# A change to a kernel

A Trainium2 kernel in Tile. Each change is traced through the code before it is run; then its result is given, and at the end why.

## The inputs

From the reference program:

~~~python
D_MODEL = 1024
BATCH = 1
SEQ = 256
DEPTH = 2
N_MIXERS = 4
D_FF = 2816
MEM_LEN = 256
X_HEADS = 4
X_HEAD_DIM = 128
X_WIDTH = X_HEADS * X_HEAD_DIM
POOL_WINDOWS = (2, 4, 8, 16)
POOL_GROUPS = len(POOL_WINDOWS)
POOL_GROUP_DIM = D_MODEL // POOL_GROUPS
DIFF_HEAD_DIM = 64
DIFF_HEADS = D_MODEL // (2 * DIFF_HEAD_DIM)
DIFF_QK = DIFF_HEADS * 2 * DIFF_HEAD_DIM
DIFF_V = DIFF_HEADS * 2 * DIFF_HEAD_DIM
Q_BLOCK = 128
MLSTM_HEADS = 4
MLSTM_HEAD_DIM = D_MODEL // MLSTM_HEADS
MLSTM_CONV = 4
MLSTM_CHUNK = 64
GLA_HEADS = 4
GLA_KEY_DIM = D_MODEL // 2 // GLA_HEADS
GLA_VALUE_DIM = D_MODEL // GLA_HEADS
GLA_GATE_RANK = 16
GLA_TAU = 16.0
GLA_CHUNK = 64
NORM_EPS = 1e-6
SUBLN_EPS = 1e-5
POOL_IN = D_MODEL + X_WIDTH
DIFF_IN = 2 * DIFF_QK + DIFF_V + X_WIDTH
MLSTM_IN = 4 * D_MODEL + 2 * MLSTM_HEADS + X_WIDTH
GLA_IN = 2 * GLA_HEADS * GLA_KEY_DIM + 2 * D_MODEL + GLA_GATE_RANK + X_WIDTH
MIX_OUT = D_MODEL + X_WIDTH
DEPTH_2 = 1
HEAD_DIM = 64
MOBA_HEADS = 8
def setup_inputs(seed=0):
    out = dict(first_inputs(seed))
    for name, value in second_inputs(seed + 1).items():
        if name != "x":
            out[name + "_2"] = value
    return out
def setup_inputs(seed=0):
    import zlib
    import numpy as np
    out = dict(_drawn_inputs(seed))
    spreads = {}
    factors = {'mem_norm_g': 6.435,
     'b_ada_2': 3.271,
     'norm_attn_2': 6.142,
     'norm_ffn_2': 6.134,
     'norm_final_2': 2.776}
    for name, (base, spread) in spreads.items():
        noise = np.random.default_rng([zlib.crc32(name.encode()), seed]).standard_normal(out[name].shape)
        drawn = base * np.exp(spread * noise) if base else spread * noise
        out[name] = __import__('jax').numpy.asarray(drawn.astype(out[name].dtype))
    for name, factor in factors.items():
        out[name] = (out[name] * factor).astype(out[name].dtype)
    return out
~~~

## The kernel

This version passes the check below. Parts that the changes do not touch are left out, as marked.

~~~python
import itertools
import math
from contextlib import ExitStack
import concourse.bass as bass
import concourse.tile as tile
from concourse import mybir
from concourse._compat import with_exitstack
F32 = mybir.dt.float32
F32R = mybir.dt.float32r
BF16 = mybir.dt.bfloat16
I32 = mybir.dt.int32
U32 = mybir.dt.uint32
AF = mybir.ActivationFunctionType
OP = mybir.AluOpType
AX = mybir.AxisListType
PSUM = bass.MemoryType.PSUM
P = 128
D = 1024
S = 256
NT = S // P
# ... lines 21 to 36 left out
def pipeline(units, order):
    for tick in range(len(units) + max(d for _, d in order)):
        for s, d in order:
            if s is None:
                yield
                continue
            n = tick - d
            if 0 <= n < len(units) and s < len(units[n]):
                units[n][s]()
        yield
@with_exitstack
def kernel_body(ctx: ExitStack, tc: tile.TileContext, A, LAY, stop=None):
    nc = tc.nc
    ctx.enter_context(tc.manual_schedule())
    V, ACT, G, PE = nc.vector, nc.scalar, nc.gpsimd, nc.tensor
    def pool(name, bufs=1, **kw):
# ... lines 53 to 58 left out
    def ptr():
        return ps.tile([P, 512], F32, name="tr", tag="tr", bufs=2)
    def psm():
        return ps.tile([P, 512], F32, name="sm", tag="sm", bufs=2)
    def small(shape, name, dt=F32, bufs=4):
        return cst.tile(shape, dt, name=name, tag=name, bufs=bufs)
    def row(ap, n=D, eng=None):
# ... lines 66 to 89 left out
    def add_weight(name, lo=0, hi=None):
        for ap, nk, w in list(chunks(name))[lo:hi]:
            items.append((ap, nk, w, None))
# ... lines 93 to 102 left out
    def split_one():
        j = st["split"]
        load_to(j + cfg["raw"])
        _, nk, w, call = items[j][:4]
# ... lines 107 to 110 left out
        else:
# ... lines 112 to 115 left out
            ACT.activation(hi[:, :n], r[:, :n], AF.Copy)
# ... lines 117 to 132 left out
    def split_more(n):
        for _ in range(n):
            split_one()
    def fetch(n):
        got, k = [], 0
        for _ in range(n):
# ... lines 139 to 148 left out
    def mm3(out, a, b, start, stop):
        PE.matmul(out, a[0], b[0], start=start, stop=False)
        PE.matmul(out, a[0], b[1], start=False, stop=False)
        PE.matmul(out, a[1], b[0], start=False, stop=stop)
    def split_evac(dst, src, scale=None, dve=False):
        hi, lo = dst
        if scale is None:
            if dve:
                V.tensor_copy(hi, src)
            else:
                ACT.activation(hi, src, AF.Copy)
            V.tensor_tensor(lo, src, hi.bitcast(F32), op=OP.subtract)
        else:
            if dve:
                V.tensor_scalar(hi, src, scale, None, op0=OP.mult)
            else:
                ACT.activation(hi, src, AF.Copy, scale=scale)
            V.scalar_tensor_tensor(lo, src, scale, hi.bitcast(F32), op0=OP.mult, op1=OP.subtract)
# ... lines 167 to 169 left out
    def proj_row(act, n, before, w=512):
        got = fetch(n)
        out = []
        for t in range(NT):
# ... lines 174 to 176 left out
            out.append(p)
        run_deferred()
        return out
    def proj_col(act, got, ct, out):
        for c, k, kt in got:
            mm3(out, c[:, k, ct * P:(ct + 1) * P], act[:, kt, :], kt == 0, kt == 7)
# ... lines 183 to 194 left out
    def drain(*gens):
        for g in gens:
            for _ in g:
                pass
    def tr(out, in_):
        PE.transpose(out, in_, ident)
    def rsq(out, ss, n, eps):
        m = small([P, 16], "ms")
        w = ss.shape[1]
        V.tensor_scalar(m[:, :w], ss, 1.0 / n, eps, op0=OP.mult, op1=OP.add)
        G.tensor_tensor(out, m[:, :w], mhalf[:, :w], op=OP.pow)
    def sumsq(src, out, scale=1.0):
        ACT.activation(junk[:, :src.shape[1]], src, AF.Square, scale=scale, accum_out=out)
    class Norm:
        deep = False
        def __init__(self, g, eng=None):
            self.g = row(g, eng=eng)
            self.rstd = small([P, NT], "rstd", bufs=3)
            self.ss = small([P, NT, 2], "ssn", bufs=2)
# ... lines 214 to 222 left out
        def T(self, t, h, dst=None):
            xg = self.xg.pop((t, h))
            p = ptr()
            for k in range(4):
                tr(p[:, k * P:(k + 1) * P], xg[:, k * P:(k + 1) * P])
            split_evac((dst or hT)[:, h * 4:h * 4 + 4, t * P:(t + 1) * P], p.rearrange("p (k t) -> p k t", k=4))
        def stats(self, t):
            s1 = small([P, 1], "ss")
            V.tensor_tensor(s1, self.ss[:, t, 0:1], self.ss[:, t, 1:2], op=OP.add)
# ... lines 232 to 237 left out
    class ModNorm:
        deep = True
        def __init__(self, i, g, hh):
# ... lines 241 to 243 left out
            self.ss = small([P, NT, 4], "ssm", bufs=2)
# ... lines 245 to 257 left out
        def stats(self, t):
            hh, ss = self.t[t], self.ss[:, t].rearrange("p (a b) -> p a b", b=2)
            s2, r, c = small([P, 2], "s2"), small([P, 1], "r2"), small([P, 1], "r3")
            V.scalar_tensor_tensor(s2[:, :1], ss[:, 0, :1], EPS, ss[:, 0, 1:], op0=OP.add, op1=OP.add)
# ... lines 262 to 265 left out
            V.tensor_tensor(s2[:, 1:], ss[:, 1, :1], ss[:, 1, 1:], op=OP.add)
            V.scalar_tensor_tensor(c, s2[:, :1], EPS, s2[:, 1:2], op0=OP.mult, op1=OP.add)
# ... lines 268 to 272 left out
            self.keep.append(keep)
        def scaled(self, t, src, c):
            hh = self.t[t]
            V.tensor_scalar(hh[:, :512], src[:, :512], c, None, op0=OP.mult)
            ACT.activation(hh[:, 512:], src[:, 512:], AF.Copy, scale=c)
        def realT(self, t):
            if self.a is None:
                self.a = small([P, 8], "ma", bufs=2)
                V.scalar_tensor_tensor(self.a, self.sc, 1.0, gains[self.i], op0=OP.add, op1=OP.mult)
            fs = []
            for h in range(2):
                p = ptr()
                for k in range(4):
                    tr(p[:, k * P:(k + 1) * P], self.t[t][:, (4 * h + k) * P:(4 * h + k + 1) * P])
                f = cst.tile([P, 512], F32, name="xg", tag="xg", bufs=2)
                for k in range(4):
                    c, q = slice(4 * h + k, 4 * h + k + 1), slice(k * P, (k + 1) * P)
                    if h:
                        ACT.activation(f[:, q], p[:, q], AF.Identity, bias=self.sh[:, c], scale=self.a[:, c])
                    else:
                        V.tensor_scalar(f[:, q], p[:, q], self.a[:, c], self.sh[:, c], op0=OP.mult, op1=OP.add)
                fs.append(f)
            for h, f in enumerate(fs):
# ... lines 296 to 300 left out
    def out_proj(act, K, groups, update, nxt, first=None):
        todo = [first] if first else []
        for h in range(2):
            p = [pmm() for _ in range(NT)]
            k0 = 0
            for gi, n in enumerate(groups):
# ... lines 307 to 327 left out
    def out_proj_k(segs, update, nxt, tail=2, ahead=None):
        p = [[pmm() for _ in range(2)] for _ in range(NT)]
        n = len(segs)
        def mm(t, h, gis, gots):
            for gi in gis:
                act, k0 = segs[gi]
                for c, k, _ in gots[gi][h]:
# ... lines 335 to 349 left out
        for t in range(NT):
            for h in range(2):
                cut = n - 1 if nxt.deep and t and h else n
                mm(t, h, range(n - tail, cut), gots)
                if cut < n:
                    was = dict(cfg)
                    cfg.update(ahead=0)
                    ahead.append(fetch(4))
# ... lines 358 to 367 left out
                if cut < n:
                    ahead.append(fetch(4))
# ... lines 370 to 373 left out
    def half_add(t, h, p):
        s = xt[t][:, h * 512:(h + 1) * 512]
        V.scalar_tensor_tensor(s, p, 0.5, s, op0=OP.mult, op1=OP.add)
    def plain_add(t, h, p):
        s = xt[t][:, h * 512:(h + 1) * 512]
        V.tensor_tensor(s, p, s, op=OP.add)
    def ada_piece(b, r):
# ... lines 381 to 384 left out
        for k in range(2):
# ... lines 386 to 388 left out
            else:
                V.scalar_tensor_tensor(acc, r[:, k], c, acc, op0=OP.mult, op1=OP.add)
        if k0 == 6:
            deferred.append(lambda: ada_sum(blk, acc))
    def ada_sum(blk, acc):
        kind, h = blk // 2, blk % 2
        p = psm()
        if kind in (2, 5):
            PE.matmul(p[0:1, :], ones[:, 0:1], acc, start=True, stop=True)
            gr = st["fp"].tile([1, 512], F32, name="gr", tag="gr", bufs=1)
            ACT.activation(gr, p[0:1, :], AF.Copy)
            nc.scalar.dma_start(gdram[kind // 3:kind // 3 + 1, h * 512:(h + 1) * 512], gr)
        else:
            for c in range(4):
                PE.matmul(p[:, c:c + 1], acc[:, c * P:(c + 1) * P], ones[:, 0:1], start=True, stop=True)
            j = kind * 8 + h * 4
            V.tensor_tensor(mod[:, j:j + 4], p[:, :4], bada[:, j:j + 4], op=OP.add)
    def bcast_rows(dst, rstd):
        p = psm()
        for t in range(NT):
            tr(p[:, t * P:(t + 1) * P], rstd[:, t:t + 1].to_broadcast([P, P]))
        ACT.activation(dst, p[:, :S], AF.Copy)
        return dst[:, None, :].to_broadcast([P, 2, S])
    def ffn(n, nxt, stk):
# ... lines 413 to 420 left out
        def finish(b, g):
            hi, lo = gT[:, 2 * b:2 * b + 2, :]
            ACT.activation(hi, g, AF.Copy)
            late.append(lambda: V.tensor_tensor(lo, g, hi.bitcast(F32), op=OP.subtract))
        s0, g0 = (fp.tile([P, 2, S], F32, name=x, tag=x, bufs=2) for x in ("silu", "gate"))
        for t, p in enumerate(proj_row(hT, 4, n.before)):
            r = n.rstd[:, t:t + 1]
            ACT.activation(s0[:, t], p[:, :256], AF.Silu, scale=r)
            V.scalar_tensor_tensor(g0[:, t], p[:, 256:], r, s0[:, t], op0=OP.mult, op1=OP.mult)
        rbb = bcast_rows(rb, n.rstd)
        for b in range(1, 11):
            s = fp.tile([P, 2, S], F32, name="silu", tag="silu", bufs=2)
            def evac(c0, m, p):
                if c0 == 0:
# ... lines 435 to 438 left out
                    if b == 1:
                        q = ptr().rearrange("p (k t) -> p k t", k=2)
                        for t in range(NT):
                            for k in range(2):
                                tr(q[:, k, t * P:(t + 1) * P], g0[:, t, k * P:(k + 1) * P])
# ... lines 444 to 448 left out
            drain(proj_cols(hT, 4, 4, evac))
        if callable(nxt):
            nxt = nxt(fp)
        if nxt.deep:
            flush()
            drain(out_proj_k([(gT, 2 * i) for i in range(11)], half_add, nxt, 3, nxt.got))
# ... lines 455 to 458 left out
    def mem_units(sp, qT, rstd, kT, v, dst, tags):
        turn = itertools.cycle(tags)
        def make(hp, t):
            e = {}
            def s0():
                p = psm()
                pv = p.rearrange("p (j m) -> p j m", j=2)
                for j in range(2):
                    PE.matmul(pv[:, j], qT[:, 2 * hp + j, t * P:(t + 1) * P], kT[:, 2 * hp + j, :], start=True, stop=True)
                rs = small([P, 1], "xscale", bufs=4)
                V.tensor_scalar(rs, rstd[:, t:t + 1], XS, None, op0=OP.mult)
                mx, nb, sm, rc = (small([P, 2], x, bufs=6) for x in ("mx", "nb", "sum", "rc"))
                V.tensor_reduce(mx, pv, axis=AX.X, op=OP.max)
                V.tensor_scalar(nb, mx, rs, -1.0, op0=OP.mult, op1=OP.mult)
                ee = sp.tile([P, 2, S], F32, name="e", tag=next(turn), bufs=1)
                for j in range(2):
                    ACT.activation(ee[:, j], pv[:, j], AF.Exp, bias=nb[:, j:j + 1], scale=rs, accum_out=sm[:, j:j + 1])
                e["e"], e["s"], e["r"] = ee, sm, rc
            def s1():
                V.reciprocal(e["r"], e["s"])
                for j in range(2):
                    V.tensor_scalar(e["e"][:, j], e["e"][:, j], e["r"][:, j:j + 1], None, op0=OP.mult)
            def s2():
                p = ptr()
                for j in range(2):
                    for m in range(2):
                        i = 2 * j + m
                        tr(p[:, i * P:(i + 1) * P], e["e"][:, j, m * P:(m + 1) * P])
                e["p"] = sp.tile([P, 4, P], F32, name="pt", tag="pt", bufs=2)
                V.tensor_copy(e["p"], p.rearrange("p (i t) -> p i t", i=4))
            def s3():
                p = ptr()
                for j in range(2):
                    for m in range(2):
                        PE.matmul(p[:, j * P:(j + 1) * P], v[:, m, (2 * hp + j) * P:(2 * hp + j + 1) * P], e["p"][:, 2 * j + m, :],
                                  start=m == 0, stop=m == 1)
                split_evac(dst[:, 2 * hp:2 * hp + 2, t * P:(t + 1) * P], p[:, :2 * P].rearrange("p (j t) -> p j t", j=2), dve=True)
            return [s0, s1, s2, s3]
        return [make(hp, t) for hp in range(2) for t in range(NT)]
    def step(*gens):
        for g in gens:
            next(g, None)
# ... lines 501 to 508 left out
    KT, VV = {}, {}
# ... lines 510 to 517 left out
    ada = list(enumerate(chunks("w_ada")))
# ... lines 519 to 538 left out
    for n in range(NE):
        while us < NE and us < AHEAD + -(-(NE - AHEAD) * (n + 1) // last):
            seq.append("u")
            us += 1
        seq.append("v")
    cnt = {"u": 0, "v": 0}
    for x_ in seq:
        n = cnt[x_]
        cnt[x_] += 1
        items.append((A["peer_u"][n], 8, P, None) if x_ == "u" else (A["peer_v"][n], 1, D, None))
# ... lines 549 to 556 left out
    V.tensor_scalar(ident, ident, 0.0, None, op0=OP.is_equal)
# ... lines 558 to 565 left out
    mrstd = small([P, NT], "mrstd", bufs=1)
    mss = small([P, NT, 2], "mss", bufs=1)
    fs = {}
    def mem_T(t, h):
        p = ptr().rearrange("p (k t) -> p k t", k=4)
        for k in range(4):
            tr(p[:, k], mt[t][:, (4 * h + k) * P:(4 * h + k + 1) * P])
        fs[t, h] = mp.tile([P, 4, P], F32, name="xg", tag="xg", bufs=4)
        V.tensor_tensor(fs[t, h], p, cols[:, 81 + 4 * h:85 + 4 * h, None].to_broadcast([P, 4, P]), op=OP.mult)
        hi, lo = mT[:, 4 * h:4 * h + 4, t * P:(t + 1) * P]
        ACT.activation(hi, fs[t, h], AF.Copy)
# ... lines 577 to 579 left out
    for h in range(2):
        lo.pop(0)()
        lo.append(mem_T(1, h))
# ... lines 583 to 585 left out
    p = [pmm() for _ in range(NT)]
    kt = 0
    for i in range(4):
        c, nk, _ = nextw()
# ... lines 590 to 595 left out
    s2 = small([P, NT], "s2")
    V.tensor_tensor(s2, mss[:, :, 0], mss[:, :, 1], op=OP.add)
# ... lines 598 to 602 left out
    for l in range(2):
        for t, p in enumerate(proj_row(mT, 4, lambda t: None) if l else p):
            ACT.activation(VV[l][:, t, :], p, AF.Copy, scale=mrstd[:, t:t + 1])
# ... lines 606 to 611 left out
        for i, _ in enumerate(proj_cols(mT, 4, 4, lambda c0, m, p, l=l: V.tensor_tensor(KT[l][:, c0:c0 + m, :], p, rbb, op=OP.mult))):
            if l == 0:
                n0.T(i // 2, i % 2)
    sng = small([P, 1], "sng", bufs=1)
    V.tensor_scalar(sng, cols[:, 80:81], 1.0 - LAM_INIT, None, op0=OP.mult)
    ll = small([P, 2], "ll", bufs=1)
    lx = lp.rearrange("p (a b) d -> p a b d", b=2)
    V.tensor_tensor(lx[:, :, 0], lx[:, :, 0], lx[:, :, 1], op=OP.mult)
    V.tensor_reduce(ll, lx[:, :, 0], axis=AX.X, op=OP.add)
    ACT.activation(ll, ll, AF.Exp)
    nlam = small([P, 1], "nlam", bufs=1)
    V.scalar_tensor_tensor(nlam, ll[:, 1:2], -LAM_INIT, ll[:, 0:1], op0=OP.add, op1=OP.subtract)
# ... lines 624 to 627 left out
    for b, lo in enumerate(BUCKET_STARTS):
        hi = BUCKET_STARTS[b + 1] if b + 1 < len(BUCKET_STARTS) else S
        G.tensor_copy(rr[:, S - hi:S - lo], tab[:, b:b + 1].to_broadcast([16, hi - lo]))
# ... lines 631 to 640 left out
    with pool("pl") as sp:
        cat = Split(sp.tile([P, 12, S], F32R, name="cat_hi"), sp.tile([P, 12, S], F32R, name="cat_lo"))
        pb = sp.tile([P, 4, 384], F32, name="poolB")
        G.dma_start(pb, A["pool_band"])
        psc = cols[:, 72:80]
        u = [sp.tile([P, D], F32, name=f"u{t}") for t in range(NT)]
        qT = sp.tile([P, 4, S], F32, name="xq")
        units = mem_units(sp, qT, n1.rstd, KT[0], VV[0], Split(cat.hi[:, 8:, :], cat.lo[:, 8:, :]), ("ea", "eb", "ec"))
        def u_part(h):
            got = fetch(4)
            for t in range(NT):
# ... lines 652 to 656 left out
                ACT.activation(u[t][:, h * 512:(h + 1) * 512], p, AF.Copy, scale=n1.rstd[:, t:t + 1])
# ... lines 658 to 660 left out
        def pooled(c0):
            p = pmm()
            for j in range(2):
                ct = c0 + j
                o = p[:, j * S:(j + 1) * S]
                PE.matmul(o, u[0][:, ct * P:(ct + 1) * P], pb[:, c0 // 2, :S], start=True, stop=False, skip_group_check=True)
                PE.matmul(o[:, P:], u[1][:, ct * P:(ct + 1) * P], pb[:, c0 // 2, S:], start=False, stop=True, skip_group_check=True)
            split_evac(hT[:, c0:c0 + 2, :], p.rearrange("p (j t) -> p j t", j=2))
        def mixed():
# ... lines 670 to 673 left out
            for ct in range(8):
                g, db = ct // 2, ct % 2
                p = psm()[:, :S]
# ... lines 677 to 679 left out
                split_evac(cat[:, ct, :], p, psc[:, ct:ct + 1])
                if ct % 2:
                    yield
        drain(u_part(0), proj_cols(hT, 4, 4, lambda c0, m, p: ACT.activation(qT[:, c0:c0 + m, :], p, AF.Copy)))
        o = out_proj_k([(cat, k) for k in range(0, 12, 2)], plain_add, n2)
        fill = itertools.chain(u_part(1), mixed(), o)
        counts = [0, 1, 1, 0, 1, 1, 1, 2] + [1] * 6
        for n, _ in zip(counts, pipeline(units, [(1, 2), (3, 3), (None, 0), (0, 0), (2, 2)])):
            for _ in range(n):
                step(fill)
        drain(fill)
# ... lines 691 to 702 left out
    with pool("df") as sp:
        cat = Split(sp.tile([P, 12, S], F32R, name="cat_hi"), sp.tile([P, 12, S], F32R, name="cat_lo"))
        nd = sp.tile([P, S], F32, name="nd")
        G.dma_start(nd, A["neg_dist"])
        v = sp.tile([P, NT, D], F32, name="v")
        qx = sp.tile([P, 4, S], F32, name="xq")
        q = [sp.tile([P, 4, S], F32, name="q", tag=f"q{b}", bufs=1) for b in range(2)]
        k = [sp.tile([P, 4, S], F32, name="k", tag=f"k{b}", bufs=1) for b in range(2)]
        rb = sp.tile([P, S], F32, name="rb")
        oh = {}
        def make(t, h):
            w = (t + 1) * P
            b = {}
            def s0():
                pc = []
                for c in range(2):
                    p = psm().rearrange("p (j s) -> p j s", j=2)
                    r = slice(c * 64, (c + 1) * 64)
                    for j in range(2):
                        PE.matmul(p[:, j, :w], q[h // 4][r, h % 4 + j, t * P:(t + 1) * P], k[h // 4][r, h % 4 + j, :w], start=True, stop=True)
                    pc.append(p)
                es, rcs, mxs, nbs, sms = [], [], [], [], []
                for c in range(2):
                    e = sp.tile([P, 2, S], F32, name="e", tag="e", bufs=6)
                    for j in range(2):
                        V.scalar_tensor_tensor(e[:, j, :w], nd[:, S - w:], 8.0 * 2.0 ** -(h + j + 1), pc[c][:, j, :w],
                                               op0=OP.mult, op1=OP.add)
                    es.append(e)
                for c in range(2):
                    e = es[c]
                    mx, nb, sm, rc = (small([P, 2], x, bufs=6) for x in ("mx", "nb", "sum", "rc"))
                    V.tensor_reduce(mx, e[:, :, :w], axis=AX.X, op=OP.max)
                    V.tensor_scalar(nb, mx, -0.125, None, op0=OP.mult)
                    for j in range(2):
                        ACT.activation(e[:, j, :w], e[:, j, :w], AF.Exp, bias=nb[:, j:j + 1], scale=0.125, accum_out=sm[:, j:j + 1])
                    sms.append(sm)
                    rcs.append(rc)
                b["e"], b["sm"], b["rc"] = es, sms, rcs
            def s1():
                es, rcs = b["e"], b["rc"]
                V.reciprocal(rcs[0], b["sm"][0])
                V.reciprocal(rcs[1], b["sm"][1])
                V.tensor_scalar(rcs[1], rcs[1], nlam, None, op0=OP.mult)
                for j in range(2):
                    V.tensor_scalar(es[1][:, j, :w], es[1][:, j, :w], rcs[1][:, j:j + 1], None, op0=OP.mult)
                for j in range(2):
                    V.scalar_tensor_tensor(es[0][:, j, :w], es[0][:, j, :w], rcs[0][:, j:j + 1], es[1][:, j, :w],
                                           op0=OP.mult, op1=OP.add)
            def s2():
# ... lines 752 to 754 left out
                for j in range(2):
                    for m in range(t + 1):
                        i = j * (t + 1) + m
                        tr(p[:, i * P:(i + 1) * P], es[0][:, j, m * P:(m + 1) * P])
                pt = sp.tile([P, 4, P], F32, name="pt", tag="pt", bufs=2)
                V.tensor_copy(pt[:, :n, :], p[:, :n * P].rearrange("p (m t) -> p m t", t=P))
                b["p"] = pt
            def s3():
                if h % 4 == 0:
                    oh[t, h // 4] = sp.tile([P, 4, P], F32, name="ov", tag="ov", bufs=2)
                ov = oh[t, h // 4]
                o = ptr()
                for j in range(2):
                    hh = h + j
                    for m in range(t + 1):
                        PE.matmul(o[:, j * P:(j + 1) * P], b["p"][:, j * (t + 1) + m, :], v[:, m, hh * P:(hh + 1) * P],
                                  start=m == 0, stop=m == t)
                ACT.activation(ov[:, h % 4:h % 4 + 2, :], o[:, :2 * P].rearrange("p (h d) -> p h d", h=2), AF.Copy)
                if h % 4 == 2:
                    b["ss"] = small([P, 4], "oss")
                    for j in range(4):
                        sumsq(ov[:, j], b["ss"][:, j:j + 1])
            def s4():
                if h % 4 == 2:
                    b["ro"] = small([P, 4], "ro")
                    rsq(b["ro"], b["ss"], P, SUBLN_EPS)
            def s5():
                if h % 4 == 2:
                    b["on"] = oh[t, h // 4]
                    V.tensor_tensor(b["on"], b["on"], b["ro"][:, :, None].to_broadcast([P, 4, P]), op=OP.mult)
            def s6():
                if h % 4 == 2:
                    p = ptr()
                    for j in range(4):
                        tr(p[:, j * P:(j + 1) * P], b["on"][:, j, :])
                    split_evac(cat[:, h - 2:h + 2, t * P:(t + 1) * P], p.rearrange("p (j t) -> p j t", j=4), sng[:, 0:1], dve=True)
            return [s0, s1, s2, s3, s4, s5, s6]
        def v_part(h):
            got = fetch(4)
            for t in range(NT):
# ... lines 795 to 799 left out
                ACT.activation(v[:, t, h * 512:(h + 1) * 512], p, AF.Copy, scale=n4.rstd[:, t:t + 1])
# ... lines 801 to 803 left out
        drain(v_part(0))
# ... lines 805 to 807 left out
        drain(qk(k[0]), qk(q[0]))
        units = [make(t, h) for g in range(2) for t in range(NT) for h in (4 * g, 4 * g + 2)]
        units += mem_units(sp, qx, n4.rstd, KT[1], VV[1], Split(cat.hi[:, 8:, :], cat.lo[:, 8:, :]), ("k0", "q0", "k1", "q1"))
        o = out_proj_k([(cat, i) for i in range(0, 12, 2)], plain_add, n5)
        fill = itertools.chain(qk(k[1]), qk(q[1]), v_part(1),
                               proj_cols(hT, 4, 4, lambda c0, m, p: ACT.activation(qx[:, c0:c0 + m, :], p, AF.Copy)), o)
        counts = [1] * 9 + [2, 0, 1, 0, 0, 2, 1, 1, 1, 0, 0] + [1, 0] * 2 + [1, 1, 0, 1, 0, 2]
        for i, _ in enumerate(pipeline(units, [(5, 6), (1, 2), (4, 4), (None, 0), (6, 6), (0, 0), (3, 3), (2, 2)])):
            for _ in range(counts[i] if i < len(counts) else 1):
                step(fill)
        drain(o)
# ... lines 819 to 822 left out
    stp = s2st.enter_context(pool("strip", side="right"))
    strip = stp.tile([P, 16, S], F32, name="strip")
    tmst = ctx.enter_context(ExitStack())
    tmp_ = tmst.enter_context(pool("flip", side="right"))
    def strips():
# ... lines 828 to 831 left out
        for b in range(9):
# ... lines 833 to 836 left out
            def turn(b=b - 1):
                p = psm()
                PE.matmul(p, flip, rs.pop(b).rearrange("p h j -> p (h j)"), start=True, stop=True)
                ACT.activation(strip[:, 2 * b:2 * b + 2, :], p.rearrange("p (h j) -> p h j", h=2), AF.Copy)
# ... lines 841 to 849 left out
    strip_hook.append(one_strip)
# ... lines 851 to 858 left out
    mvp = [pmm() for _ in range(NT)]
    iqp, ixp = pmm(), psm()
# ... lines 861 to 866 left out
    ACT.activation(ixs[:68, :S], ixp[:68, :S], AF.Copy)
    proj_col(hT, got, 0, iqp[:, :S])
    idx = []
    for t in range(NT):
        idx.append(psm())
        PE.transpose(idx[t][:, :68], ixs[:68, t * P:(t + 1) * P], ident[:68, :68])
# ... lines 873 to 875 left out
    class Gated:
        def __init__(self, g):
            self.g = g
        def __call__(self, t, h, p):
            s = slice(h * 512, (h + 1) * 512)
            tmp = cst.tile([P, 512], F32, name="xg", tag="xg", bufs=2)
            V.tensor_tensor(tmp, p, self.g[:, s], op=OP.mult)
            V.tensor_tensor(xt[t][:, s], xt[t][:, s], tmp, op=OP.add)
    atst = ctx.enter_context(ExitStack())
    sp = atst.enter_context(pool("at"))
    fut = sp.tile([P, S], F32, name="fut")
    nc.scalar.dma_start(fut, A["neg_dist"])
    iqT = sp.tile([P, 2, S], F32, name="iqT")
    ikT = sp.tile([P, S], F32, name="ikT")
    iw = sp.tile([P, NT, 4], F32, name="iw")
    M = sp.tile([P, NT, S], F32, name="M")
    yA = Split(sp.tile([P, 4, S], F32R, name="yA_hi"), sp.tile([P, 4, S], F32R, name="yA_lo"))
    yB = Split(hT.hi[:, 4:8, :], hT.lo[:, 4:8, :])
    aq = sp.tile([P, 8, S], F32, name="aq", tag="aq", bufs=1)
    ak = sp.tile([P, 8, S], F32, name="ak", tag="ak", bufs=1)
    av = sp.tile([P, NT, D], F32, name="av")
    iks = []
    for t in range(NT):
        p = idx[t]
        if t == 0:
            ACT.activation(av[:, t, :512], mvp[t], AF.Copy)
        V.tensor_scalar(iw[:, t], p[:, 64:68], 0.5, None, op0=OP.mult)
        ss, ri = small([P, 1], "ss"), small([P, 1], "r2")
        sumsq(p[:, :64], ss)
        rsq(ri, ss, 64, EPS)
        iks.append(sp.tile([P, 2, 64], F32, name="ik", tag="ik", bufs=2))
        for j in range(2):
            V.tensor_scalar(iks[t][:, j], p[:, :64], ri, None, op0=OP.mult)
    ACT.activation(iqT, iqp.rearrange("p (j t) -> p j t", j=2), AF.Copy)
    split_more(4)
    ACT.activation(av[:, 1, :512], mvp[1], AF.Copy)
    V.tensor_scalar(fut, fut, NEG / 2, NEG, op0=OP.is_lt, op1=OP.mult)
    g1 = row(gdram[0])
    gb = row(A["b_ada_2"][0, 2048:3072])
    G.tensor_tensor(g1, g1, gb, op=OP.add)
    run_deferred()
    def select(t):
        w = (t + 1) * P
        sc = sp.tile([P, S], F32, name="score", tag="score", bufs=2)
        rel = {}
        for j in range(2):
            p = psm().rearrange("p (i s) -> p i s", i=2)
            r = slice(j * 64, (j + 1) * 64)
            for i in range(2):
                PE.matmul(p[:, i, :w], iqT[r, i, t * P:(t + 1) * P], ikT[r, :w], start=True, stop=True)
            rel[j] = sp.tile([P, 2, S], F32, name="rel", tag="rel", bufs=2)
            ACT.activation(rel[j][:, :, :w], p[:, :, :w], AF.Relu)
        for h in range(4):
            x_ = rel[h % 2][:, h // 2, :w]
            c = iw[:, t, h:h + 1]
            if h == 0:
                V.tensor_scalar(sc[:, :w], x_, c, None, op0=OP.mult)
            else:
                V.scalar_tensor_tensor(sc[:, :w], x_, c, sc[:, :w], op0=OP.mult, op1=OP.add)
        V.tensor_tensor(sc[:, :w], sc[:, :w], fut[:, S - w:], op=OP.add)
        yield
        for i in range(8):
            m8 = small([P, 8], "m8")
            V.max(m8, sc[:, :w])
            V.match_replace(sc[:, :w], m8, sc[:, :w], USED)
            if i % 2:
                yield
        V.tensor_scalar(M[:, t, :w], sc[:, :w], USED, NEG, op0=OP.not_equal, op1=OP.mult)
        yield
    def col_evac(dst, b):
        return lambda c0, m, p: ACT.activation(dst[:, 4 * b + c0:4 * b + c0 + m, :], p, AF.Copy)
    def v_part():
        got = fetch(4)
        for t in range(NT):
            p = pmm()
            rows_mm(p, hT, got[:4], t, 0, 512, 8)
            yield
            rows_mm(p, hT, got[4:], t, 0, 512, 8)
            ACT.activation(av[:, t, 512:], p, AF.Copy)
            if t:
                run_deferred()
            yield
# ... lines 958 to 1018 stand in the diff
    se = [select(0), select(1)]
    for i, _ in enumerate(itertools.chain(proj_cols(hT, 4, 4, col_evac(aq, 0)), proj_cols(hT, 4, 4, col_evac(ak, 0)))):
        if i == 0:
            for t in range(NT):
                q_ = ptr()
# ... lines 1024 to 1040 stand in the diff
    got = m2.got
    def q_rows(b, t):
        p = pmm()
        rows_mm(p, hT, got[b], t, 0, 512, 8)
        return p
    p = q_rows(0, 0)
    m2.finish()
    atst.close()
    s2st.close()
    pqst = ctx.enter_context(ExitStack())
    pq = pqst.enter_context(pool("pq"))
    v16 = [pq.tile([P, 16, 16], F32, name=f"v16{t}") for t in range(NT)]
    i16 = [pq.tile([P, 16, 16], U32, name=f"i16{t}") for t in range(NT)]
    q1st = ctx.enter_context(ExitStack())
    pq1 = q1st.enter_context(pool("pq1"))
    subk = pq1.tile([P, 16, P], F32, name="subk")
    nc.scalar.dma_start(subk, A["subk"])
    def top16(jobs):
        for r in range(2):
            a, b = 8 * r, 8 * r + 8
            for v_, i_, src in jobs:
                V.max(v_[:, a:b], src)
            for v_, i_, src in jobs:
                V.max_index(i_[:, a:b], v_[:, a:b], src)
            if r == 0:
                for v_, i_, src in jobs:
                    V.match_replace(src, v_[:, a:b], src, USED)
    jobs = []
    def pop():
        if jobs:
            top16(jobs.pop(0))
    def score(b, qT, t):
        p = ptr()
        for j in range(4):
            PE.matmul(p[:, j * P:(j + 1) * P], qT[:, j, t * P:(t + 1) * P], subk[:, 4 * b + j, :], start=True, stop=True)
        sc = pq.tile([P, 4, P], F32, name="sc", tag="sc", bufs=4)
        ACT.activation(sc, p.rearrange("p (j n) -> p j n", j=4), AF.Copy)
        jobs.append([(v16[t][:, 4 * b + j], i16[t][:, 4 * b + j], sc[:, j]) for j in range(4)])
    qr = {}
    def keep_rows(b, t, p):
        qr[b, t] = pq1.tile([P, 512], F32, name="qr", tag="qr", bufs=4)
        if t:
            ACT.activation(qr[b, t], p, AF.Copy)
        else:
            V.tensor_copy(qr[b, t], p)
    def turned():
        for b in range(2):
            qT = pq1.tile([P, 4, S], F32, name="pqT", tag="pqT", bufs=2)
            for t in range(NT):
                p = ptr()
                for j in range(4):
                    tr(p[:, j * P:(j + 1) * P], qr[b, t][:, j * P:(j + 1) * P])
                ACT.activation(qT[:, :, t * P:(t + 1) * P], p.rearrange("p (j t) -> p j t", j=4), AF.Copy)
                yield
                score(b, qT, t)
                yield
    tq = turned()
    keep_rows(0, 0, p)
    keep_rows(1, 0, q_rows(1, 0))
    step(tq)
    keep_rows(0, 1, q_rows(0, 1))
    split_more(4)
    step(tq)
    keep_rows(1, 1, q_rows(1, 1))
    step(tq)
    pop()
    late_scores = []
    for b in range(2, 4):
        if b == 3:
            cfg["ahead"] = 2
        qT = pq1.tile([P, 4, S], F32, name="pqU", tag="pqU", bufs=2)
        for i, _ in enumerate(proj_cols(hT, 4, 4, lambda c0, m, p: ACT.activation(qT[:, c0:c0 + m, :], p, AF.Copy))):
            step(tq)
            if b == 2:
                step(tq)
            if late_scores:
                late_scores.pop(0)()
            pop()
        late_scores = [lambda b=b, qT=qT, t=t: score(b, qT, t) for t in range(NT)]
    for f in late_scores:
# ... lines 1121 to 1128 left out
    def s_step():
        n = len(act)
        u, _, _ = nextw()
        p = psm()[:, :S]
# ... lines 1133 to 1147 left out
    def route():
# ... lines 1149 to 1152 left out
        for t in range(NT):
            ib.append(pq2.tile([P, 16, 16], BF16, name="ib", tag="ib", bufs=2))
# ... lines 1155 to 1157 left out
            V.tensor_tensor(cand.rearrange("p h (a b) -> p h a b", a=16), vv[:, :, 0, :, None].to_broadcast([P, 8, 16, 16]),
                            vv[:, :, 1, None, :].to_broadcast([P, 8, 16, 16]), op=OP.add)
            yield 2.6
            gs.append(pq2.tile([P, 8, 16], F32, name="gs", tag="gs", bufs=2))
            pos.append(pq2.tile([P, 8, 16], U32, name="pos", tag="pos", bufs=2))
# ... lines 1163 to 1165 left out
            fl.append(pq2.tile([P, 3, P], F32, name="fl", tag="fl", bufs=2))
            gv = fl[t][:, 2].rearrange("p (h k) -> p h k", h=8)
            V.tensor_tensor(gv, gs[t], gs[t][:, :, 0:1].to_broadcast([P, 8, 16]), op=OP.subtract)
            iv = ib[t].rearrange("p (h s) k -> p h s k", s=2)
            for s_ in range(2):
# ... lines 1171 to 1175 left out
                V.tensor_tensor(e, io16[:, None].to_broadcast([P, 8, 16, 16]), pb[:, :, None, :].to_broadcast([P, 8, 16, 16]),
                                op=OP.is_equal)
                V.tensor_tensor(e, e, iv[:, :, s_, :, None].to_broadcast([P, 8, 16, 16]), op=OP.mult)
                yield 4.0
                for w in (8, 4, 2):
                    V.tensor_tensor(e[:, :, :w, :], e[:, :, :w, :], e[:, :, w:2 * w, :], op=OP.add)
                V.tensor_tensor(fl[t][:, s_].rearrange("p (h k) -> p h k", h=8), e[:, :, 0, :], e[:, :, 1, :], op=OP.add)
                yield 1.8
        for t in range(NT):
            gv = fl[t][:, 2].rearrange("p (h k) -> p h k", h=8)
            ACT.activation(fl[t][:, 2], fl[t][:, 2], AF.Exp)
            sm = small([P, 8], "gsum")
            V.tensor_reduce(sm, gv, axis=AX.X, op=OP.add)
            V.reciprocal(sm, sm)
            V.tensor_tensor(gv, gv, sm[:, :, None].to_broadcast([P, 8, 16]), op=OP.mult)
        yield 3.0
        for t in range(NT):
            p = ptr()
            for j in range(3):
                tr(p[:, j * P:(j + 1) * P], fl[t][:, j])
# ... lines 1196 to 1205 left out
    def keep_up(dt, last=FIRST):
        nonlocal clock
        clock += dt
        while len(act) < last and 1.6 * len(act) < clock:
            drain(s_step())
# ... lines 1211 to 1221 left out
    def pairs(x, ts):
        return x[:, ts].rearrange("p (g j) -> p g j", j=2)[:, :, None, :].to_broadcast([P, 4, P, 2])
    def g_onehot(bt):
        ts = slice(bt * 8, bt * 8 + 8)
        ind = io2[:, None].to_broadcast([P, 4, P, 2])
        B = gp1.tile([P, 4, P, 2], BF16, name="oh2", tag="oh2", bufs=2)
        V.tensor_tensor(B, ind, pairs(i2T, ts), op=OP.is_equal)
        e = gp1.tile([P, 4, P, 2], BF16, name="oh1", tag="oh1", bufs=1)
        V.tensor_tensor(e, ind, pairs(i1T, ts), op=OP.is_equal)
        a3 = []
        for c in range(3):
            a3.append(gp1.tile([P, 4, P, 2], BF16, name="a3", tag="a3", bufs=6))
            V.tensor_tensor(a3[c], e, pairs(gp[:, c], ts), op=OP.mult)
        return bt, B, a3
    def g_mm(bt, B, a3):
        ps_ = []
        for q in range(2):
            p = pmm().rearrange("p (t i) -> p t i", t=4)
            for t in range(4):
                k = 4 * q + t
                for c in range(3):
                    PE.matmul(p[:, t], B[:, k // 2, :, k % 2], a3[c][:, k // 2, :, k % 2], start=c == 0, stop=c == 2)
            ps_.append(p)
        return bt, ps_
    def g_out(bt, ps_):
# ... lines 1247 to 1249 left out
        for q, p in enumerate(ps_):
            ACT.activation(stage[g][:, :, o + 4 * q:o + 4 * q + 4], p.rearrange("p t i -> p i t"), AF.Copy)
# ... lines 1252 to 1299 left out
    for i, (kind, arg) in enumerate(quanta):
# ... lines 1301 to 1312 left out
        if t == 0:
# ... lines 1314 to 1316 left out
            if n == NE // 2 + 8:
                V.tensor_tensor(g2, g2, gb2, op=OP.add)
                gf = row(A["norm_final_2"], eng=nc.sync)
            vs[n], _, _ = nextw()
# ... lines 1321 to 1329 left out
    fss = small([P, NT, 2], "ssn", bufs=2)
    fr = small([P, NT], "fr", bufs=1)
# ... lines 1332 to 1334 left out
    def rms(t):
        V.scalar_tensor_tensor(fr[:, t:t + 1], fss[:, t, :1], EPS, fss[:, t, 1:], op0=OP.add, op1=OP.add)
# ... lines 1337 to 1344 left out
def _np_layout(inputs):
# ... lines 1346 to 1348 left out
    def pack(name, w, widths, kg=2, order=None):
# ... lines 1350 to 1356 left out
        parts, pieces, off, c = [], [], 0, 0
        for wd in widths:
            for k in range(0, K, kg):
                nk = min(kg, K - k)
                parts.append(w[k:k + nk, :, c:c + wd].transpose(1, 0, 2).reshape(-1))
                pieces.append((off, nk, wd))
                off += P * nk * wd
            c += wd
        out[name], lay[name] = np.concatenate(parts), pieces
# ... lines 1366 to 1397 left out
    for win in (2, 4, 8, 16):
        m = ((i <= t) & (i > t - win)) / np.minimum(t + 1, win).astype(np.float32)
        m = m.astype(np.float32) - (i == t).astype(np.float32)
        band.append(np.concatenate([m[:P], m[P:, P:]], 1))
# ... lines 1402 to 1419 left out
~~~

## The check

Each version is built for the chip and then run in the instruction-level simulator with its race detector on. The run must end, and the outputs must be finite and agree with the reference within bounds. A version can fail by a data race, a semaphore race, a deadlock, NaN or inf, wrong values, a read of memory that it has not written, or a refusal by the build. The simulator fills memory that was never written with NaN and refuses most reads of bytes that still belong to an earlier tile. Tile gives a tile its slot at its first write; tiles of one tag take their slots in the order in which the code first writes them, while other ready work may be reordered; a deadlock over slots is found when the kernel is built.

## Change 1, to the kernel above

~~~diff
--- before.py
+++ after.py
@@ -958,61 +958,61 @@
     def make(t, g):
         w = (t + 1) * P
         b = {}
-        def s0():
-            pj = []
+        parts = 2 if t else 1
+        heads = 4 // parts
+        def scored():
+            ps_ = [psm() for _ in range(parts)]
             for j in range(2):
-                p = psm().rearrange("p (i s) -> p i s", i=2)
                 r = slice(j * 64, (j + 1) * 64)
                 for i in range(2):
-                    ct = 2 * g + i
-                    PE.matmul(p[:, i, :w], aq[r, ct, t * P:(t + 1) * P], ak[r, ct, :w], start=True, stop=True)
-                pj.append(p)
-            b["e"], b["s"] = [], []
-            for j in range(2):
-                bias = strip[:, 4 * g + j:4 * g + j + 3:2, S - w:]
-                e = sp.tile([P, 2, S], F32, name="e", tag="e", bufs=6)
-                V.scalar_tensor_tensor(e[:, :, :w], pj[j][:, :, :w], 0.125, bias, op0=OP.mult, op1=OP.add)
+                    ct, c = 2 * g + i, i if t else 2 * i + j
+                    PE.matmul(ps_[j if t else 0][:, c * w:(c + 1) * w], aq[r, ct, t * P:(t + 1) * P], ak[r, ct, :w], start=True, stop=True)
+            return ps_
+        def s0():
+            ps_ = scored()
+            mx, sm = (small([P, 4], x, bufs=6) for x in ("mx4", "sum4"))
+            b["e"], b["s"] = [], sm
+            for k, p in enumerate(ps_):
+                e = sp.tile([P, 2, S], F32, name="e", tag="e", bufs=6).rearrange("p i (a s) -> p (i a) s", s=w)
+                bias = strip[:, 4 * g + k:4 * g + k + 3:2, :] if t else strip[:, 4 * g:4 * g + 4, P:]
+                V.scalar_tensor_tensor(e, p.rearrange("p (i s) -> p i s", s=w), 0.125, bias, op0=OP.mult, op1=OP.add)
                 b["e"].append(e)
             if g >= 2:
-                for j in range(2):
-                    e = b["e"][j][:, :, :w]
-                    V.tensor_tensor(e, e, M[:, t, None, :w].to_broadcast([P, 2, w]), op=OP.add)
-            for j in range(2):
-                e = b["e"][j]
-                mx, nb, sm = (small([P, 2], x, bufs=6) for x in ("mx", "nb", "sum"))
-                V.tensor_reduce(mx, e[:, :, :w], axis=AX.X, op=OP.max)
-                V.tensor_scalar(nb, mx, -1.0, None, op0=OP.mult)
-                for i in range(2):
-                    ACT.activation(e[:, i, :w], e[:, i, :w], AF.Exp, bias=nb[:, i:i + 1], accum_out=sm[:, i:i + 1])
-                b["s"].append(sm)
+                for e in b["e"]:
+                    V.tensor_tensor(e, e, M[:, t, None, :w].to_broadcast([P, heads, w]), op=OP.add)
+            for k, e in enumerate(b["e"]):
+                c = k * heads
+                V.tensor_reduce(mx[:, c:c + heads], e, axis=AX.X, op=OP.max, negate=True)
+                for i in range(heads):
+                    ACT.activation(e[:, i], e[:, i], AF.Exp, bias=mx[:, c + i:c + i + 1], accum_out=sm[:, c + i:c + i + 1])
         def s1():
-            rcs = [small([P, 2], "rc", bufs=6) for _ in range(2)]
-            for j in range(2):
-                V.reciprocal(rcs[j], b["s"][j])
-            for j in range(2):
-                for i in range(2):
-                    e = b["e"][j][:, i, :w]
-                    V.tensor_scalar(e, e, rcs[j][:, i:i + 1], None, op0=OP.mult)
+            rc = small([P, 4], "rc4", bufs=6)
+            V.reciprocal(rc, b["s"])
+            for c in range(4):
+                e = b["e"][c // heads][:, c % heads]
+                if c < 2:
+                    V.tensor_scalar(e, e, rc[:, c:c + 1], None, op0=OP.mult)
+                else:
+                    ACT.activation(e, e, AF.Copy, scale=rc[:, c:c + 1])
         def s2():
-            n = 2 * (t + 1)
             b["p"] = []
-            for j in range(2):
+            for e in b["e"]:
                 p = ptr()
-                for i in range(2):
-                    for m in range(t + 1):
-                        c = i * (t + 1) + m
-                        tr(p[:, c * P:(c + 1) * P], b["e"][j][:, i, m * P:(m + 1) * P])
+                for c in range(4):
+                    i, m = divmod(c, t + 1)
+                    tr(p[:, c * P:(c + 1) * P], e[:, i, m * P:(m + 1) * P])
                 pt = sp.tile([P, 4, P], F32, name="pt", tag="pt", bufs=4)
-                V.tensor_copy(pt[:, :n, :], p[:, :n * P].rearrange("p (m t) -> p m t", t=P))
+                V.tensor_copy(pt, p.rearrange("p (m t) -> p m t", t=P))
                 b["p"].append(pt)
         def s3():
             p = psm()
             for i in range(2):
                 for j in range(2):
                     h = 4 * g + 2 * i + j
+                    pt, c = (b["p"][j], 2 * i) if t else (b["p"][0], 2 * i + j)
                     for m in range(t + 1):
                         PE.matmul(p[j * 64:(j + 1) * 64, i * P:(i + 1) * P], av[:, m, h * 64:(h + 1) * 64],
-                                  b["p"][j][:, i * (t + 1) + m, :], start=m == 0, stop=m == t)
+                                  pt[:, c + m, :], start=m == 0, stop=m == t)
             y, c = (yA, 2 * g) if g < 2 else (yB, 2 * g - 4)
             split_evac(y[:, c:c + 2, t * P:(t + 1) * P], p[:, :2 * P].rearrange("p (i t) -> p i t", i=2), dve=True)
         return [s0, s1, s2, s3]
@@ -1024,17 +1024,20 @@
                 tr(q_[:, :P], iks[t].rearrange("p a b -> p (a b)"))
                 ACT.activation(ikT[:, t * P:(t + 1) * P], q_[:, :P], AF.Copy)
         else:
-            step(*se)
-    drain(*se)
+            step(*(se if i == 1 else se[1:] if i == 7 else se[:1]))
     nhh = iter(("aq", "ak"))
     m2 = ModNorm(1, None, lambda t: sp.tile([P, D], F32, name="hh2", tag=next(nhh), bufs=1))
     o = out_proj_k([(yA, 0), (yA, 2), (yB, 0), (yB, 2)], Gated(g1), m2, 2, m2.got)
     fill = itertools.chain(proj_cols(hT, 4, 4, col_evac(aq, 1)), proj_cols(hT, 4, 4, col_evac(ak, 1)), v_part(), o)
     units = [make(t, g) for h in range(2) for t in range(NT) for g in (2 * h, 2 * h + 1)]
     counts = [1, 0] + [1] * 7 + [0, 2, 0, 1, 0, 2, 0, 1, 0, 2, 1, 0, 0]
-    for n, _ in zip(counts, pipeline(units, [(1, 2), (None, 0), (3, 3), (2, 2), (0, 0)])):
+    for i, (n, _) in enumerate(zip(counts, pipeline(units, [(1, 2), (None, 0), (3, 3), (2, 2), (0, 0)]))):
         for _ in range(n):
             step(fill)
+        if 1 <= i <= 4:
+            step(se[1])
+        elif i == 5:
+            drain(*se)
     drain(fill)
     if stop == "attn":
         return dump(xt)
~~~

### Trace

1. The hunks, in order.
- `scored()`: the score matmuls move into a helper. `parts` is 1 for t=0 and 2 for t=1, so t=0 takes one `psm()` tile (tag "sm", bufs=2) and t=1 takes two. The output column block is `c = i if t else 2 * i + j`.
- `s0`: new tags "mx4" and "sum4" ([P,4], bufs=6), a rearranged `e`, a new bias slice of `strip`, `negate=True` in place of `nb`.
- `s1`: one reciprocal into "rc4"; two of the four scalings move to ScalarE.
- `s2`: four transposes per `e` into one `ptr()` tile, full copy to "pt".
- `s3`: new index `pt[:, c + m, :]`.
- Second hunk: the steps of `se[1]` are delayed into the pipeline loop, and `drain(*se)` moves to i=5.

2. Shapes for t=1. With w=256, `ps_[j][:, i*256:(i+1)*256]` fills 512 fp32 columns, one 2 KiB bank per j. The rearrange `"p i (a s) -> p (i a) s"` with s=256 gives a=1, so `e` is [P,2,256]. The bias `strip[:, 4g+k:4g+k+3:2, :]` has heads 4g+k and 4g+k+2 over 256 columns, which equals the old slice at S-w=0. For g=3, k=1 the slice is 13:16:2, heads 13 and 15, inside the 16 rows of `strip`.

3. Shapes for t=0. With w=128, a=2 and `e` is [P,4,128], contiguous. Block c=2i+j holds ct=2g+i, rows j*64, which `s3` names head `4 * g + 2 * i + j` = 4g+c. The bias `strip[:, 4g:4g+4, P:]` is [P,4,128] in that same order, and `P:` equals the old `S - w:`. All 512 columns of `ps_[0]` are written, so the full read by `scalar_tensor_tensor` is covered. That instruction has one PSUM tensor input and one SBUF input, which VectorE allows.

4. Do two row tiles write one bank? The operands are `aq[r, ...]` and `ak[r, ...]` with `r = slice(j * 64, (j + 1) * 64)`, so K=64 and the start partition is 0 for j=0 and 64 for j=1. The Trainium skill, "TensorE: Matmul & The Clock Gate", states that the row of the tile position follows the operands' start partition and that matmuls in distinct row groups run concurrently, a few nanoseconds apart.
For t=1 the target is `ps_[j]`: two live tiles, two banks.
For t=0 the target is `ps_[0]` for both j. The issue sequence is:
- j=0, i=0: rows 0-63, columns 0:128
- j=0, i=1: rows 0-63, columns 256:384
- j=1, i=0: rows 64-127, columns 128:256
- j=1, i=1: rows 64-127, columns 384:512

Each output has M=128, so each covers all four quadrants of the one bank. The second and third matmuls are adjacent on TensorE and belong to different row tiles.

5. Is anything placed between them? No other instruction stands in `scored()`, and the columns are disjoint, so no data dependency joins the two. Tile serialises same-bank pairs of two different engines; two TensorE instructions get queue order only, and that order does not keep different row tiles from overlapping. The Trainium skill, "PSUM — Partial Sum Buffer", states that different row tiles may not access one bank at the same time, that software has to synchronise them, and that such writes to one bank and quadrant raise the collision error at four or more columns. Here each writes 128 columns. The removed line `p = psm().rearrange("p (i s) -> p i s", i=2)` inside `for j in range(2)` was what gave each row tile its own bank. The first unit is `make(0, 0)`, so the conflict arises in `s0` at pipeline tick 0, and again in every t=0 unit.

6. Accumulation bits in that bank. All four matmuls have `start=True, stop=True`; each clears bits and overwrites its own columns, and nothing accumulates. No value is lost that way.

7. The softmax. `negate=True` is meant to give -max, which replaces `nb`; the Trainium skill does not say whether `tensor_reduce` takes this argument, and the verdict does not rest on it. With c=k*heads, t=1 writes `mx` columns 0:2 and 2:4, and t=0 writes 0:4. `sm` is written at the same columns, so `V.reciprocal(rc, b["s"])` reads four written columns. In `s1`, c=3 gives `b["e"][1][:, 1]` for t=1 and `b["e"][0][:, 3]` for t=0, both matching `sm[:, 3]`. The ScalarE Copy with a [P,1] scale has the operand form an ACTIVATE accepts.

8. Transposes and values. For t=1, `divmod(c, 2)` gives block 2i+m, and `s3` reads `b["p"][j][:, 2i+m]`. For t=0, `divmod(c, 1)` gives (c,0), and `s3` reads `b["p"][0][:, 2i+j]`. All four blocks of `p` are written in both cases, so the full copy is covered. In `s3` the K dimension is 128 and j selects output partitions, which are column tiles on disjoint quadrants.

9. Is `M` written before it is read? `select` yields six times: once after the scores, four times in the top-k loop, once after the write of `M`. `step(se[1])` at i == 7 implies eight trips, i=0 to 7. `se[0]` steps at i=1 to 6, six steps, so `M[:, 0]` is written in the first loop. `se[1]` steps at i=1 and i=7, two steps. The order has a `(None, 0)` entry, so `pipeline` yields twice per tick: i=2k in the middle of tick k and i=2k+1 at its end. Steps at i=1 to 4 bring `se[1]` to six, so `M[:, 1]` is written in the middle of tick 2, and `drain(*se)` at i=5 catches any remainder. The units run (t,g) = (0,0), (0,1), (1,0), (1,1), (0,2), (0,3), (1,2), (1,3). `M[:, 0]` is first read at tick 4 and `M[:, 1]` at tick 6, both after the writes.

10. Slots. Both `select` generators do their matmuls at i=1, and each `psm()` tile is read by the Relu inside the same step. "rel" (bufs=2) is consumed before the first yield, and "score" has two tiles for two slots. Tag "e" holds at most three units between `s0` at tick n and `s2` at tick n+2; `s2` precedes `s0` in a tick, so at most four older tiles plus two new ones fit in six. "pt" holds at most four. The body of `proj_cols` is left out. The three new small tags add 18 padded tiles, while two use no more PSUM than before.

11. Weighing. Shapes, head order, the writes of `M` and the slot counts all close. The one fault shown by the printed lines is the shared bank at t=0: unsynchronised TensorE writes from row tiles 0 and 64 into `ps_[0]`, present on every schedule and met in the first unit. The version is expected to fail as a PSUM bank conflict, reported as a data race.

Verdict before the run: it fails with a data race (chance of passing: 14 in 100).

### Result

The version failed with a data race.

~~~text
PsumBankConflict: PSUM bank conflict (core 0): PE WRITE(sm_11496) and the earlier PE WRITE(sm_11496) both use PSUM bank 7, partitions 0-31, and nothing orders them: the earlier instruction is PE instruction #7222 and engine PE is only synchronized with PE instructions through #7148. PSUM collision: two Tensor Engine matmuls from different row tiles (stationary operands at SBUF partitions 0 and 64, tiling mode 64x128) write the same PSUM bank quadrant (partitions 0-127 and 0-127) without ordering. The PE array runs different row tiles of one tiling mode concurrently; on trn2 this is NRT error 1004 (PSUM_COLLISION) at 4 or more fp32 columns per matmul and silently wrong sums at 1-2 columns.
Prior Instruction I-11498 :  PE Matmult out=[dt.float32@sm_11496_set+256:[[512, 128], [1, 128]]] in=[dt.float32@ak_11074_set+256:[[2048, 64], [1, 128]], dt.float32@aq_11073_set+256:[[2048, 64], [1, 128]]] start_tensor_calc=True stop_tensor_calc=True tile_size=(64, 128) tile_position=(0, 0) 
Current Instruction I-11499 :  PE Matmult out=[dt.float32@sm_11496_set+128:[[512, 128], [1, 128]]] in=[dt.float32@ak_11074_set+131072:[[2048, 64], [1, 128]], dt.float32@aq_11073_set+131072:[[2048, 64], [1, 128]]] start_tensor_calc=True stop_tensor_calc=True tile_size=(64, 128) tile_position=(64, 0) 
~~~

## Trying a fix

Steps 4 and 5 found this fault: `sm_11496` is `ps_[0]` of a t=0 unit, and I-11498 (row 0, column 256) and I-11499 (row 64, column 128) are its second and third matmuls in bank 7. Each `j` needs its own bank; `e` can stay packed.

~~~diff
--- before.py
+++ after.py
@@ -962,10 +962,10 @@
         heads = 4 // parts
         def scored():
-            ps_ = [psm() for _ in range(parts)]
+            ps_ = [psm() for _ in range(2)]
             for j in range(2):
                 r = slice(j * 64, (j + 1) * 64)
                 for i in range(2):
-                    ct, c = 2 * g + i, i if t else 2 * i + j
-                    PE.matmul(ps_[j if t else 0][:, c * w:(c + 1) * w], aq[r, ct, t * P:(t + 1) * P], ak[r, ct, :w], start=True, stop=True)
+                    ct = 2 * g + i
+                    PE.matmul(ps_[j][:, i * w:(i + 1) * w], aq[r, ct, t * P:(t + 1) * P], ak[r, ct, :w], start=True, stop=True)
             return ps_
         def s0():
@@ -974,8 +974,9 @@
             b["e"], b["s"] = [], sm
             for k, p in enumerate(ps_):
-                e = sp.tile([P, 2, S], F32, name="e", tag="e", bufs=6).rearrange("p i (a s) -> p (i a) s", s=w)
-                bias = strip[:, 4 * g + k:4 * g + k + 3:2, :] if t else strip[:, 4 * g:4 * g + 4, P:]
-                V.scalar_tensor_tensor(e, p.rearrange("p (i s) -> p i s", s=w), 0.125, bias, op0=OP.mult, op1=OP.add)
-                b["e"].append(e)
+                if k < parts:
+                    b["e"].append(sp.tile([P, 2, S], F32, name="e", tag="e", bufs=6).rearrange("p i (a s) -> p (i a) s", s=w))
+                e = b["e"][k] if t else b["e"][0][:, k:k + 3:2]
+                bias = strip[:, 4 * g + k:4 * g + k + 3:2, S - w:]
+                V.scalar_tensor_tensor(e, p[:, :2 * w].rearrange("p (i s) -> p i s", s=w), 0.125, bias, op0=OP.mult, op1=OP.add)
             if g >= 2:
                 for e in b["e"]:
~~~

Row tiles 0 and 64 now write two live `psm()` tiles, hence two banks, as before the change. For t=0, `k:k + 3:2` puts heads 4g+k and 4g+k+2 into blocks k and k+2, so all four blocks of the packed `e` are written and only written PSUM columns are read. The two "sm" slots match the old demand. The remaining risk is a later fault, in the `negate` form or the delayed `se[1]`, that the first one hid. Chance of passing: 87 in 100.

The patched version passed the check.

The pass confirms that a separate `psm()` tile per `j` ends the conflict, and that no fault of the build or simulator stood behind it; the patched version was not run on a chip. The patch cures the fault and adds no wait between the two row tiles' matmuls. It gives up the single "sm" tile and the single bias-add at t=0, but keeps the packed `e`, the merged max and the rest of the change.

## Why change 1 failed

The rule comes from the Trainium skill, "PSUM — Partial Sum Buffer": different row tiles may not access one bank at the same time, and software must synchronise them. Before the change, `p = psm()` inside `for j in range(2)` gave each row tile its own bank. A chip would be harmed: the skill page records error 1004 at four or more fp32 columns per matmul, and these write 128 (not run on a chip).

The trace in hindsight. The trace's forecast of a data race was right. Steps 4 and 5 decided it: they listed the four t=0 matmuls into `ps_[0]` and picked out the adjacent pair that the message reports.

Step 9 inferred eight trips from `i == 7`, and step 10 could not check what the left-out body of `proj_cols` takes from the PSUM slots. Step 7 left `negate=True` open. The patched version leaves that argument, the delayed `se[1]` steps and the new tags untouched, so its pass closes those doubts for the build and the simulator only. The trace named no second fault, and the run showed none.

To carry over. When a change packs the outputs of matmuls with K below 128 into one PSUM tile, compare the start partitions of their operands: different row tiles writing the same quadrant of one bank can collide even on disjoint columns, unless they are synchronised or given separate tiles.
